# A change to a kernel

A Trainium2 kernel in Tile for eight cores. Each change is traced through the code before it is run; then its result is given, and at the end why.

## The inputs

From the reference program:

~~~python
D_MODEL = 1024
BATCH = 1
SEQ = 512
DEPTH = 2
HEAD_DIM = 64
BLOCK = 128
A_GROUPS = ((128, 1), (512, 4), (2048, 16))
A_HEADS = 8
A_TOTAL_HEADS = len(A_GROUPS) * A_HEADS
B_Q_HEADS = 8
B_KV_HEADS = 2
B_WINDOW = 128
C_HEADS = 8
C_Q_RANK = 256
C_KV_RANK = 128
C_NOPE = 64
C_ROPE = 32
C_V = 64
ROPE_BASE = 10000.0
REL_BUCKETS = 32
REL_MAX_DIST = 2048
N_REL_HEADS = A_TOTAL_HEADS + B_Q_HEADS
N_BRANCH = 3
BRANCH_WIDTH = 512
D_FF = 2816
CONV_WIDTH = 3
ALPHA = (2 * DEPTH) ** 0.25
BETA = (8 * DEPTH) ** -0.25
LN_EPS = 1e-5
RMS_EPS = 1e-6
NEG = -1e30
A_QKV_COLS = len(A_GROUPS) * 3 * A_HEADS * HEAD_DIM
B_Q_COLS = B_Q_HEADS * HEAD_DIM
B_KV_COLS = 2 * B_KV_HEADS * HEAD_DIM
C_DQ_COLS = C_Q_RANK
C_DKV_COLS = C_KV_RANK + C_ROPE
GATE_COLS = N_BRANCH * D_MODEL
D_IN = IN_SPLITS[-1] + GATE_COLS
kernel_name = "hybrid_dilated_swa_mla_convglu_block"
_drawn_inputs = setup_float32
def setup_float32(seed: int = 0) -> dict:
    key = jax.random.key(0)
    ks = jax.random.split(key, 20)
    f32 = jnp.float32
    nrm = lambda k, shape, scale: jax.random.normal(k, shape, f32) * scale
    return {
        'x': jax.random.normal(ks[0], (BATCH, SEQ, D_MODEL), f32),
        'rel_table': nrm(ks[1], (REL_BUCKETS, N_REL_HEADS), 0.2),
        'w_in': nrm(ks[2], (DEPTH, D_MODEL, D_IN), D_MODEL ** -0.5),
        'b_gate': nrm(ks[3], (DEPTH, GATE_COLS), 0.01),
        'sinks': nrm(ks[4], (DEPTH, B_Q_HEADS), 0.5),
        'q_norm_g': 1.0 + nrm(ks[5], (DEPTH, C_Q_RANK), 0.05),
        'kv_norm_g': 1.0 + nrm(ks[6], (DEPTH, C_KV_RANK), 0.05),
        'w_uq': nrm(ks[7], (DEPTH, C_Q_RANK, C_HEADS * (C_NOPE + C_ROPE)), C_Q_RANK ** -0.5),
        'w_ukv': nrm(ks[8], (DEPTH, C_KV_RANK, C_HEADS * (C_NOPE + C_V)), C_KV_RANK ** -0.5),
        'w_branch': nrm(ks[9], (DEPTH, N_BRANCH, BRANCH_WIDTH, D_MODEL), BRANCH_WIDTH ** -0.5 * BETA),
        'w_out': nrm(ks[10], (DEPTH, D_MODEL, D_MODEL), D_MODEL ** -0.5 * BETA),
        'ln1_g': 1.0 + nrm(ks[11], (DEPTH, D_MODEL), 0.05),
        'ln1_b': nrm(ks[12], (DEPTH, D_MODEL), 0.01),
        'w_ffn_up': nrm(ks[13], (DEPTH, D_MODEL, 2 * D_FF), D_MODEL ** -0.5),
        'conv_w': nrm(ks[14], (DEPTH, CONV_WIDTH, 2 * D_FF), CONV_WIDTH ** -0.5),
        'conv_b': nrm(ks[15], (DEPTH, 2 * D_FF), 0.01),
        'w_ffn_down': nrm(ks[16], (DEPTH, D_FF, D_MODEL), D_FF ** -0.5 * BETA),
        'ln2_g': 1.0 + nrm(ks[17], (DEPTH, D_MODEL), 0.05),
        'ln2_b': nrm(ks[18], (DEPTH, D_MODEL), 0.01),
    }
def setup_float32(seed=0):
    import zlib
    import numpy as np
    out = dict(_drawn_inputs(seed))
    spreads = {}
    factors = {'rel_table': 8.0,
     'b_gate': 8.0,
     'sinks': 8.0,
     'q_norm_g': 8.0,
     'kv_norm_g': 8.0,
     'w_uq': 2.96,
     'ln1_b': 3.887,
     'conv_b': 8.0,
     'ln2_b': 4.029}
    for name, (base, spread) in spreads.items():
        noise = np.random.default_rng([zlib.crc32(name.encode()), seed]).standard_normal(out[name].shape)
        drawn = base * np.exp(spread * noise) if base else spread * noise
        out[name] = __import__('jax').numpy.asarray(drawn.astype(out[name].dtype))
    for name, factor in factors.items():
        out[name] = (out[name] * factor).astype(out[name].dtype)
    return out
def setup_inputs():
    return {k: jnp.asarray(v).astype(jnp.bfloat16) for k, v in setup_float32(0).items()}
~~~

## The kernel

This version passes the check below. Parts that the changes do not touch are left out, as marked.

~~~python
import math
import ml_dtypes
import numpy as np
import concourse.bass as bass
from concourse import mybir
BF = mybir.dt.bfloat16
F32 = mybir.dt.float32
HF = mybir.dt.float16
A = mybir.AluOpType
AF = mybir.ActivationFunctionType
AX = mybir.AxisListType.X
G = [list(range(8))]
NEG = -1e30
ALPHA = 4.0 ** 0.25
# ... lines 15 to 25 left out
def _onehot():
    def block(n, valid, dist):
        d = np.arange(n) - 127
        oh = np.zeros((33, n), np.float32)
        ok = valid(d)
        b = _t5_bucket(np.maximum(dist(d), 0))
        for j in range(n):
            oh[b[j] if ok[j] else 32, j] = 1.0
        return oh
# ... lines 35 to 39 left out
def kernel(tc, ins, outs):
    nc = tc.nc
    bf = ml_dtypes.bfloat16
    pid = nc.partition_id()
    sync, vec, act, pool, pe = nc.sync, nc.vector, nc.scalar, nc.gpsimd, nc.tensor
# ... lines 45 to 55 left out
    cst_np = np.concatenate([ident_np, np.ones((128, 128), np.float32), perm_np.reshape(128, 512), causal_T, causal_Q,
                             np.full((128, 128), NEG, np.float32), 16.0 * ident_np], 1).astype(bf)
    cst_d = nc.inline_tensor(cst_np, name="cst_bf")
    oh_d = nc.inline_tensor(oh_np.astype(bf), name="cst_oh")
# ... lines 60 to 64 left out
    rope_k_d = nc.inline_tensor(rope_k, name="cst_rk")
    rope_q = np.concatenate([np.ones((64, 512), np.float32), np.concatenate([cos, cos], 1).T, np.concatenate([-sin, sin], 1).T], 0)
    rope_q_d = nc.inline_tensor(np.ascontiguousarray(rope_q), name="cst_rq")
    mask4_np = (p[:, None] % 4 == np.arange(4)[None, :]).astype(np.float32) / 16
    mask4_d = nc.inline_tensor(mask4_np, name="cst_m4")
    scratch = nc.dram_tensor("toep", [128, L], BF)
    with tc.sbuf_pool(name="cst", bufs=1) as cp, tc.sbuf_pool(name="wgt", bufs=1) as wp, \
            tc.sbuf_pool(name="sb", bufs=1) as sb, tc.psum_pool(name="ps", bufs=1) as pp:
        BUFS = {"a": 5, "o": 1, "g": 2}
        def psum(name, tag="a"):
            return pp.tile([128, 512], F32, name=name, tag=tag, bufs=BUFS[tag])
        def bcast(ap2, n):
            return ap2.unsqueeze(2).to_broadcast([ap2.shape[0], ap2.shape[1], n])
        def after(dma, ins):
            tc.add_manual_dep(dma.ins, ins.ins.name,
                              mybir.DependencyInfo(mybir.DependencyClass.Sync, mybir.DependencyReason.DATA), reason="load turn")
        def order(later, earlier):
            if later is not None and earlier is not None:
                tc.add_manual_dep(later.ins, earlier.ins.name,
                                  mybir.DependencyInfo(mybir.DependencyClass.NoSync, mybir.DependencyReason.DATA), reason="engine turn")
        cst = cp.tile([128, cst_np.shape[1]], BF, name="cst")
        sync.dma_start(out=cst[:, 0:256], in_=cst_d[:, 0:256])
        ident = cst[:, 0:128]
        ones = cst[:, 128:256]
        perm = cst[:, 256:768].rearrange("p (b i) -> p b i", b=4)
        cauT = cst[:, 768:896]
        cauQ = cst[:, 896:1024]
        negt = cst[:, 1024:1152]
        id16 = cst[:, 1152:1280]
        inv_n = cp.tile([128, 1], BF, name="inv_n")[:]
        vec.memset(inv_n, 1.0 / 1024.0)
        xnat = sb.tile([128, 4, 1024], BF, name="xnat", tag="ev")
# ... lines 97 to 106 stand in the diff
            for h in range(2):
                ld(out=t[:, 4 * h:4 * h + 4, :], in_=src[:, 4 * h:4 * h + 4, :])
            return t
        def load_in(l, js):
            src = ins["w_in"][l].rearrange("(k p) n -> p k n", p=128)
            a = lambda g, w: g * 1536 + w * 512 + pid * 64
            bq = 4608 + pid * 64
            bk = 5120 + (pid // 4) * 64
            bv = 5248 + (pid // 4) * 64
            wt = []
            cols = ((a(0, 0), a(1, 0)), (a(0, 1), a(1, 1)), (a(2, 0), bq), (a(2, 1), bk),
                                          (a(0, 2), bv), (a(1, 2), a(2, 2)))
            for j in js:
                c0, c1 = cols[j]
                t = wp.tile([128, 8, 128], BF, name=f"w_t{j}")
                ld(out=t[:, :, 0:64], in_=src[:, :, bass.ds(c0, 64)])
                ld(out=t[:, :, 64:128], in_=src[:, :, bass.ds(c1, 64)])
                wt.append(t)
            return wt
        def load_gate(l):
            src = ins["w_in"][l].rearrange("(k p) n -> p k n", p=128)
            wg = []
            for b in range(3):
                t = wp.tile([128, 8, 128], BF, name=f"w_g{b}")
                ld(out=t[:], in_=src[:, :, bass.ds(5792 + b * 1024 + pid * 128, 128)])
                wg.append(t)
            return wg
        def load_cu(l):
            wuq = wp.tile([128, 2, 128], BF, name="w_uq")
            ld(out=wuq[:, :, 0:96], in_=ins["w_uq"][l].rearrange("(k p) n -> p k n", p=128)[:, :, bass.ds(pid * 96, 96)])
            wukv = wp.tile([128, 128], BF, name="w_ukv")
            ld(out=wukv[:], in_=ins["w_ukv"][l][:, bass.ds(pid * 128, 128)])
            return wuq, wukv
        def load_br(l):
            wb = wp.tile([128, 3, 8, 128], BF, name="w_br")
            src = ins["w_branch"][l].rearrange("b (h d) n -> d b h n", d=64)
            for hf in range(2):
                for b in range(3):
                    ld(out=wb[64 * hf:64 * hf + 64, b, :, :], in_=src[:, b, :, bass.ds(pid * 128, 128)])
            wo = wp.tile([128, 8, 128], BF, name="w_o")
            ld(out=wo[:], in_=ins["w_out"][l].rearrange("(k p) n -> p k n", p=128)[:, :, bass.ds(pid * 128, 128)])
            return wb, wo
        def load_u(l):
            wu = wp.tile([128, 8, 704], BF, name="w_u")
            src = ins["w_ffn_up"][l].rearrange("(k p) n -> p k n", p=128)
            for h in range(2):
                ld(out=wu[:, :, 352 * h:352 * h + 352], in_=src[:, :, bass.ds(pid * 352 + 2816 * h, 352)])
            return wu
        def load_d(l):
            wd = wp.tile([128, 3, 1024], BF, name="w_d")
# ... lines 157 to 184 stand in the diff
        vec.memset(nhalf[:], -0.5)
# ... lines 186 to 212 stand in the diff
            for tb in range(4):
                pe.matmul(ps[:, 128 * tb:128 * tb + 128], lhsT=xnat[:, tb, 128 * k:128 * k + 128], rhs=ident,
                          start=(tb == 0), stop=(tb == 3), skip_group_check=True)
            if k % 2:
                vec.tensor_copy(xT[:, k, :], ps[:])
            else:
                act.copy(xT[:, k, :], ps[:])
        xres = sb.tile([128, 512], F32, name="xres", tag="xres")
        pool.tensor_copy(xres[:], xT[:, bass.ds(pid, 1), :].rearrange("p o t -> p (o t)"))
        rtb = cp.tile([33, 4, 128], BF, name="rtb")
        vec.tensor_copy(rtb[:], rt[:].unsqueeze(2).to_broadcast([33, 4, 128]))
        tv = cp.tile([128, L], BF, name="tv")
        for g in range(4):
            o0, o1 = int(oh_off[g]), int(oh_off[g + 1])
            ps = psum("ps_tv", "g")
            pe.matmul(ps[:, 0:o1 - o0], lhsT=rtb[:, g, :], rhs=oh[:, o0:o1], start=True, stop=True)
# ... lines 229 to 232 left out
        for g in range(4):
            t = cp.tile([128, widths[g]], BF, name=f"bT{g}")
            src = bass.AP(scratch[:, :].tensor, int(oh_off[g]) + 127, [[L - 1, 128], [1, widths[g]]])
            pool.dma_start(out=t[:], in_=src)
            bT.append(t)
        pm = cp.tile([128, 70], F32, name="pm")
        pmc = cp.tile([128, 48], F32, name="pmc")
        pmh = cp.tile([128, 6], F32, name="pmh")
        pmch = cp.tile([128, 48], F32, name="pmch")
        pmb = cp.tile([128, 64], BF, name="pmb")
        vgb = cp.tile([128, 2, 16, 2], BF, name="vgb")
        dgc = {}
        gbo = cp.tile([128, 2, 2, 2], F32, name="gbo")
        def diag(eng, l, hf):
            if l not in dgc:
                dgc[l] = cp.tile([128, 2, 9, 128], HF, name="dgc")
            c0 = 12 * (2 * l + hf)
            return eng.tensor_tensor(dgc[l][:, hf, :, :], ident.unsqueeze(1).to_broadcast([128, 9, 128]),
                              bcast((pmch if hf else pmc)[:, c0:c0 + 9], 128), op=A.mult)
        def corr_rows(dst, l, which, parts, turn_):
            ps = psum("ps_cr", "g")
            off = 0
            for w, c0, c1 in parts:
                for k in range(8):
                    i_ = pe.matmul(ps[0:2, off:off + c1 - c0], lhsT=vgb[:, which, 8 * l + k, :], rhs=w[:, k, c0:c1],
                              start=(k == 0), stop=(k == 7), skip_group_check=True)
                    order(i_, turn_)
                off += c1 - c0
            act.copy(dst, ps[0:2, 0:off])
        def params_a():
            ps = psum("ps_pm", "g")
            pe.matmul(ps[:, 0:70], lhsT=prA[:], rhs=ident[0:70, 0:70], start=True, stop=True)
            vec.tensor_copy(pm[:], ps[:, 0:70])
            vec.tensor_scalar(pmh[:], ps[:, 64:70], 0.5, None, op0=A.mult)
            vec.tensor_copy(pmb[:], ps[:, 0:64])
            for l in range(2):
                for w_ in range(2):
                    for i in range(2):
                        pool.tensor_copy(gbo[:, l, w_, i:i + 1], pm[:, bass.ds(pid + 32 * w_ + 16 * i + 8 * l, 1)])
            vec.tensor_copy(vgb[:, :, :, 0], pmb[:].rearrange("p (w s k) -> p w s k", w=2, s=2)[:, :, 0, :])
            vec.tensor_copy(vgb[:, :, :, 1], pmb[:].rearrange("p (w s k) -> p w s k", w=2, s=2)[:, :, 1, :])
        def params_b(turn_):
            ps = psum("ps_pm", "g")
            i_ = pe.matmul(ps[:, 0:48], lhsT=prB[:], rhs=ident[0:48, 0:48], start=True, stop=True)
            order(i_, turn_)
            vec.tensor_copy(pmc[:], ps[:, 0:48])
            vec.tensor_scalar(pmch[:], ps[:, 0:48], 0.5, None, op0=A.mult)
        col = lambda i: pm[:, i:i + 1]
        bQ = []
        def build_bq():
            for g in range(4):
                wide = widths[g] == 256
                t = cp.tile([128, 512 if wide else 128], BF, name=f"bQ{g}")
                ps = psum("ps_bq", "g")
                pe.matmul(ps[:, 0:128], lhsT=bT[g][:, 0:128], rhs=ident, start=True, stop=True)
                if wide:
                    pe.matmul(ps[:, 128:256], lhsT=bT[g][:, 128:256], rhs=ident, start=True, stop=True)
# ... lines 290 to 295 left out
                bQ.append(t)
        v0b = cp.tile([128, 4, 2, 65], HF, name="v0b")
        v12 = cp.tile([128, 4, 2, 65], HF, name="v12")
        vC = cp.tile([128, 4, 65], HF, name="vC")
# ... lines 300 to 302 left out
        cn = cp.tile([64, 512], F32, name="cn")
        vec.memset(cn[:], 0.0)
        def stat_bc(m, j):
            return m[:, j:j + 1].to_broadcast([128, 128])
        def layer(l, X, W, nxt):
            if l:
                w_c, w_t, w_g = W["c"], W["t"], W["g"]
                wuq, wukv = W["cu"]
                xT, rB, rst, msr = X["y"], X["rB"], X["rst"], X["msr"]
                crow = W["crow"]
            else:
                w_c, w_t, w_g, (wuq, wukv), (wb, wo), (wu, wd) = W
                xT, xres = X[0], (X[1], sb.tile([128, 512], F32, name="xg"))
            ev_c = sb.tile([128, 8, 8, 64], HF, name="ev_c", tag="ev")
            oev = [sb.tile([128, 8, 256], HF, name=f"oev{b}") for b in range(3)]
            osend = [sb.tile([128, 256], HF, name=f"osend{b}") for b in range(3)]
            csend = sb.tile([128, 8, 64], HF, name="csend")
            order(pool.tensor_copy(wuq[:, :, 96:112], wuq[:, :, 80:96]), X["pw"] if l else None)
            order(pool.tensor_copy(wuq[:, :, 112:128], wuq[:, :, 64:80]), X["pw"] if l else None)
            with tc.collective(replica_groups=G, shared_outs=[ev_c[:]] + [o[:] for o in oev], sems=4, stream="att") as cc:
                s_c, s_o = cc.sems[0], cc.sems[1:]
                xo = sb.tile([128, 8, 64], HF, name="xo")
# ... lines 325 to 359 stand in the diff
                    rk = ropek
                    for k in range(8):
                        vec.tensor_copy(xo[:, k, :], xT[:, k, bass.ds(pid * 64, 64)])
                        pe.matmul(pc[0:64, 0:416], lhsT=xo[:, k, :], rhs=w_c[:, k, :], start=(k == 0), stop=(k == 7))
                ps = pc
                ss = sb.tile([64, 2], F32, name="c_ss")
                junk = sb.tile([64, 256], BF, name="c_junk")
# ... lines 367 to 369 left out
                if l:
                    vec.tensor_scalar(ss[:], ss[:], rc[:, 1:2], 1e-6, op0=A.mult, op1=A.add)
# ... lines 372 to 374 left out
                if l:
                    vec.tensor_scalar(rs[:], rs[:], rc[:, 0:1], None, op0=A.mult)
                vec.scalar_tensor_tensor(cn[:, 0:256], ps[0:64, 0:256], rs[:, 0:1], gqk[:, l, 0:256], op0=A.mult, op1=A.mult)
                vec.scalar_tensor_tensor(cn[:, 256:384], ps[0:64, 256:384], rs[:, 1:2], gqk[:, l, 256:384], op0=A.mult, op1=A.mult)
                kr = sb.tile([64, 2, 32], F32, name="c_kr")
                vec.tensor_tensor(kr[:, 0, :], ps[0:64, 384:416], rk[:, 0:32], op=A.mult)
                vec.tensor_tensor(kr[:, 1, 0:16], ps[0:64, 400:416], rk[:, 32:48], op=A.mult)
                vec.tensor_tensor(kr[:, 1, 16:32], ps[0:64, 384:400], rk[:, 48:64], op=A.mult)
# ... lines 383 to 387 left out
                ps = psum("ps_ct", "o")
                for j in range(8):
                    pe.matmul(ps[:, 64 * j:64 * j + 64], lhsT=chl[:, j // 4, 128 * (j % 4):128 * (j % 4) + 128], rhs=ident[0:64, 0:64],
# ... lines 391 to 396 left out
                for j in range(4):
                    if not l:
                        pst_[j] = psum("ps_t")
                        for k in range(8):
                            pe.matmul(pst_[j][:], lhsT=w_t[j][:, k, :], rhs=xT[:, k, :], start=(k == 0), stop=(k == 7))
                    ps = pst_[j]
                    t = sb.tile([128, 512], HF, name=f"qk{j}")
                    if l:
                        vec.scalar_tensor_tensor(t[:], ps[:], 1.0 if j % 2 else 0.125, rB[:], op0=A.mult, op1=A.mult)
# ... lines 406 to 409 left out
                    qk.append(t)
                q01, k01, q2b, k2b = qk
                xr = xT[:].rearrange("p k (i r) -> p k r i", r=4)
                ps = psum("ps_v", "g")
                for tb in range(4):
                    for k in range(8):
                        pe.matmul(ps[:, 128 * tb:128 * tb + 128], lhsT=xT[:, k, 128 * tb:128 * tb + 128], rhs=w_t[4][:, k, :],
                                  start=(k == 0), stop=(k == 7 and not l))
                    if l:
                        pe.matmul(ps[:, 128 * tb:128 * tb + 128], lhsT=msr[:, 128 * tb:128 * tb + 128], rhs=crow[:, 928:1056], start=False, stop=True)
                vps = ps[:].rearrange("p (t w d) -> p t w d", t=4, w=2)
                if l:
                    vec.tensor_tensor(v0b[:, :, :, 0:64], vps, rst[:].unsqueeze(2).unsqueeze(3).to_broadcast([128, 4, 2, 64]), op=A.mult)
                else:
                    vec.tensor_copy(v0b[:, :, :, 0:64], vps)
                ps = psum("ps_v", "g")
                for r in range(4):
                    for k in range(8):
# ... lines 428 to 434 stand in the diff
                    vec.tensor_tensor(v12[:, :, :, 0:64], vps, rm[:].unsqueeze(2).unsqueeze(3).to_broadcast([128, 4, 2, 64]), op=A.mult)
                else:
                    act.copy(v12[:, :, :, 0:64], vps)
                if not l:
# ... lines 439 to 444 stand in the diff
                        ps = psum(name)
                        bias = bq[:] if hb == 0 else bq[:, 256:512].unsqueeze(1).to_broadcast([128, 2, 256])
                        pe.matmul(ps[:], lhsT=ident, rhs=bias, start=True, stop=False, skip_group_check=True)
                        for u in range(2):
                            qb = 2 * hb + u
                            lt = q[lo:lo + 64, 128 * qb:128 * qb + 128]
                            if qb == 0:
# ... lines 452 to 455 left out
                        out.append(ps)
                    return out
                def s_dil(q, k, lo, bq, name):
                    ps = psum(name)
                    pe.matmul(ps[:], lhsT=ident, rhs=bq[:].unsqueeze(1).to_broadcast([128, 4, 128]), start=True, stop=False, skip_group_check=True)
# ... lines 461 to 474 left out
                vec.tensor_tensor(m0x[:], bcast(m0[:], 4), mask4[:].unsqueeze(1).to_broadcast([128, 4, 4]), op=A.mult)
                psm = psum("ps_m", "o")
# ... lines 477 to 480 left out
                vec.scalar_tensor_tensor(mA[:], psm[:, 0:4], 16.0, mA[:], op0=A.mult, op1=A.max)
                nA = sb.tile([128, 4], HF, name="nA")
                vec.tensor_scalar(nA[:], mA[:], -1.0 / 16, None, op0=A.mult)
# ... lines 484 to 487 left out
                vec.tensor_scalar(mBb[:], mB[:], sink[:, l:l + 1], -1.0 / 16, op0=A.max, op1=A.mult)
                esB = sb.tile([128, 4], F32, name="esB")
                act.activation(esB[:], mBb[:], AF.Exp, scale=16.0, bias=sink[:, l:l + 1])
                cT = lambda j: ev_c[:, j, :, :].rearrange("p r t -> p (r t)")
                psq = psum("ps_cq")
# ... lines 493 to 499 left out
                vec.tensor_tensor(rq[:], psq[:], ropeq[:], op=A.mult)
                act.copy(qC[:], rq[:])
                vec.tensor_tensor(qCl[:], rq[:], qC[:], op=A.subtract)
                ps = psum("ps_ck")
# ... lines 504 to 509 left out
                ps = psum("ps_cv")
# ... lines 511 to 515 left out
                for qbs in ((3,), (0, 2), (1,)):
                    ps = psum("ps_sc")
                    off = 0
                    for i, qb in enumerate(qbs):
                        n = 128 * (qb + 1)
                        sc_ = pe.matmul(ps[:, off:off + n], lhsT=qC[:, 128 * qb:128 * qb + 128], rhs=kC[:, 0:n], start=(i == 0), stop=False, skip_group_check=True)
                        pe.matmul(ps[:, off + n - 128:off + n], lhsT=ident, rhs=cauQ, start=False, stop=True, skip_group_check=True)
                        off += n
                    off = 0
                    for qb in qbs:
                        n = 128 * (qb + 1)
                        vec.tensor_reduce(mC[:, qb:qb + 1], ps[:, off:off + n], axis=AX, op=A.max)
                        off += n
                nC = sb.tile([128, 4], HF, name="nC")
                vec.tensor_scalar(nC[:], mC[:], -1.0 / 16, None, op0=A.mult)
# ... lines 531 to 579 left out
                for kbs in ((0,), (1, 3), (2,)):
                    ps = psum("ps_pc")
                    t = sb.tile([128, 512], HF, name=f"pC{kbs[0]}")
                    off = 0
# ... lines 584 to 631 left out
                def cor_u(hf, turn_):
                    corr_rows(crow_u[:, 352 * hf:352 * hf + 352], l, 0, [(wu, 352 * hf, 352 * hf + 352)], turn_)
                if not l:
                    order(pool.tensor_scalar(xres[1][:], xres[0][:], gbo[:, 0, 0, 0:1], 2.0 * ALPHA, op0=A.mult, op1=A.mult), kdone)
                else:
                    X["resid"](kdone)
                    xres = X["xr"], X["xg"]
                ps = psum("ps_o", "o")
# ... lines 640 to 652 left out
                ps = psum("ps_o", "o")
# ... lines 654 to 660 left out
                for b in range(3):
                    ps = psum("ps_g", "g")
                    for k in range(8):
                        i_ = pe.matmul(ps[:], lhsT=w_g[b][:, k, :], rhs=xT[:, k, :], start=(k == 0), stop=(k == 7 and not l))
                        order(i_, pB_ if b else None)
                        gate_ = i_
                    t = sb.tile([128, 512], HF, name=f"th{b}")
                    gsrc = ps
                    if l:
                        pe.matmul(ps[:], lhsT=crow[:, 1184 + 128 * b:1312 + 128 * b], rhs=msr[:], start=False, stop=True)
                        gsrc = t
                        vec.tensor_tensor(t[:], ps[:], rB[:], op=A.mult)
                    act.activation(t[:], gsrc[:], AF.Tanh, scale=0.5, bias=pmh[:, 3 * l + b:3 * l + b + 1])
                    th.append(t)
# ... lines 675 to 678 left out
            for n_, b in enumerate((2, 0, 1)):
                pss = [psum("ps_b") for _ in range(2)]
# ... lines 681 to 685 left out
                for h in range(2):
                    vec.scalar_tensor_tensor(t[:, 256 * h:256 * h + 256], th[b][:, 256 * h:256 * h + 256], 1.0, pss[h][:, 0:256], op0=A.add, op1=A.mult)
                if n_ == 1:
                    vec.tensor_tensor(t[:], t[:], pr_[0][:], op=A.add)
                pr_.append(t)
# ... lines 691 to 700 left out
            for hf in range(2):
                order(diag(vec, l, hf), msd_)
# ... lines 703 to 705 left out
            N1 = norm(l, 0, mix, xres, 2.0 * ALPHA, 4e-5)
# ... lines 707 to 712 left out
            y1, rB1, msr1 = N1["y"], N1["rB"], N1["msr"]
            def mains(j, h, turn_=None):
                m = ms_[j]
                ps = up[j, h] = psum("ps_u")
                first = None
                for hf in range(2):
                    c0 = 352 * hf + 128 * j
# ... lines 720 to 726 stand in the diff
                    pe.matmul(ps[0:m, 256 * hf:256 * hf + 256], lhsT=crow_u[:, c0:c0 + m], rhs=msr1[:, 256 * h:256 * h + 256],
                              start=False, stop=True, skip_group_check=True)
                vec.tensor_tensor(U[j][0:m, :, 2 + 256 * h:258 + 256 * h], ps[0:m, :].rearrange("p (a t) -> p a t", a=2),
                                  rB1[0:m, 256 * h:256 * h + 256].unsqueeze(1).to_broadcast([m, 2, 256]), op=A.mult)
                return first
            def conv_glu(j, h):
                m = ms_[j]
                ps = psum("ps_k", "g")
                for hf in range(2):
                    for tap in range(3):
                        c0 = 256 * h + tap
                        pe.matmul(ps[0:m, 256 * hf:256 * hf + 256], lhsT=dgc[l][0:m, hf, 2 * tap + j if j < 2 else 6 + tap, 0:m], rhs=U[j][0:m, hf, c0:c0 + 256],
                                  start=(hf == 0 and tap == 0), stop=(tap == 2), skip_group_check=True)
                bg, bv = 24 * l + 9 + j, 24 * l + 21 + j
                tg = sb.tile([128, 256], HF, name="tg", tag=f"tg{(j + h) % 2}")
                gg = sb.tile([128, 256], HF, name="gg", tag=f"gg{(j + h) % 2}")
                act.activation(tg[0:m, :], ps[0:m, 0:256], AF.Tanh, scale=0.5, bias=pmch[0:m, bg:bg + 1])
# ... lines 744 to 756 stand in the diff
                hd.append(conv_glu(j, h))
            pdone = N1["pw"]
            if l == 0:
                nxt(first_u)
            N1["resid"](pdone)
            dev = [sb.tile([128, 8, 256], HF, name=f"dev{h}", tag=f"md{h}") for h in range(2)]
            P = [sb.tile([128, 8, 256], HF, name=f"P{h}", tag=f"oev{h}") for h in range(2)]
            with tc.collective(replica_groups=G, shared_outs=[d[:] for d in dev], sems=2, stream="dwn") as cc:
                for h in range(2):
                    sl = slice(256 * h, 256 * h + 256)
                    for m in range(8):
                        ps = psum("ps_d")
# ... lines 769 to 776 left out
            def down(h, ps):
                if l == 0 and h == 1:
                    cr = W1["crow"] = wp.tile([2, 1568], HF, name="crow")
                    corr_rows(cr[:, 0:416], 0, 1, [(W1["c"], 0, 416)], lastd)
                    corr_rows(cr[:, 416:672], 0, 1, [(w, 0, 128) for w in W1["t"][0:2]], lastd)
                for k in range(8):
                    pe.matmul(ps[:, 0:256], lhsT=ident, rhs=dev[h][:, k, :], start=(k == 0), stop=(k == 7))
            N2 = norm(l, 1, down, (N1["xr"], N1["xg"]), ALPHA, 1e-5)
            return N2
        def norm(l, which, part, xres, alpha, eps):
            last = l == 1 and which == 1
            yev = sb.tile([128, 8, 512], HF, name=f"yev{which}", tag="xT" if which else "ev")
# ... lines 789 to 792 left out
            sq = sb.tile([128, 512], BF, name="sq")
            with tc.collective(replica_groups=G, shared_outs=[yev[:], stev[0][:], stev[1][:]], sems=4, stream=f"ln{which}") as cc:
                for h in range(2):
                    sl = slice(256 * h, 256 * h + 256)
                    ps = psum("ps_y")
                    part(h, ps)
                    vec.scalar_tensor_tensor(yg[:, sl], ps[:, 0:256], gbo[:, l, which, 0:1], xg[:, sl], op0=A.mult, op1=A.add)
                    vec.scalar_tensor_tensor(yb[:, sl], xres[:, sl], alpha, ps[:, 0:256], op0=A.mult, op1=A.add)
                    inc = cc.remote_dma_broadcast_einops(yev[:, :, sl], yg[:, sl], remote_sem=cc.sems[h], repeat="R p f -> S p R f")
                    cc.wait_inc(cc.sems[h], inc, acquire=[yev[:, :, sl]])
                    act.activation(sq[:, sl], yb[:, sl], AF.Square)
                    pst = psum("ps_st", "o")
# ... lines 805 to 807 left out
                    for u in range(2):
                        tb = 2 * h + u
                        st1 = pe.matmul(pst[:, 2 + u:3 + u], lhsT=sq[:, 128 * tb:128 * tb + 128], rhs=inv_n, start=False, stop=True, skip_group_check=True)
                    st = sb.tile([128, 4], F32, name=f"st{h}")
                    vec.tensor_copy(st[:], pst[:, 0:4])
                    inc = cc.remote_dma_broadcast_einops(stev[h][:], st[:], remote_sem=cc.sems[2 + h], repeat="R p f -> S p R f")
                    cc.wait_inc(cc.sems[2 + h], inc, acquire=[stev[h][:]])
            rB = sb.tile([128, 512], HF, name=f"rB{which}")
# ... lines 816 to 822 stand in the diff
                vec.tensor_reduce(tot[:], stev[h][:].rearrange("p r c -> p c r"), axis=AX, op=A.add)
                var = sb.tile([128, 2], F32, name=f"var{h}")
                vec.tensor_tensor(var[:], tot[:, 0:2], tot[:, 0:2], op=A.mult)
                vec.tensor_tensor(var[:], tot[:, 2:4], var[:], op=A.subtract)
                vec.tensor_scalar(var[:], var[:], 0.0, eps, op0=A.max, op1=A.add)
                msd = sb.tile([128, 2, 2], HF, name=f"msd{h}")
                vec.tensor_scalar(msd[:, :, 0], tot[:, 0:2], -1.0, None, op0=A.mult)
                rh = sb.tile([128, 2], HF, name=f"rh{h}")
                pw = pool.tensor_tensor(rh[:], var[:], nhalf[:, 0:2], op=A.pow)
                vec.tensor_tensor(msd[:, :, 1], var[:], rh[:], op=A.mult)
# ... lines 833 to 839 stand in the diff
                psb = psum("ps_bm", "g")
                for u in range(2):
                    bc[h] = pe.matmul(psb[:, 128 * u:128 * u + 128], lhsT=stat_bc(rh, u), rhs=ident, start=(u == 0), stop=True, skip_group_check=True)
                act.copy(rB[:, sl], psb[:, 0:256])
                for u in range(2):
# ... lines 845 to 851 stand in the diff
                tt = sb.tile([128, 512], F32, name="xrt", tag="rq")
                order(pool.tensor_tensor(tt[:], yb[:], nmuB[:], op=A.add), turn_)
                pool.tensor_tensor(tt[:], tt[:], rB[:], op=A.mult)
                pool.tensor_scalar(xr[:], tt[:], gb[:, 0:1], gb[:, 1:2], op0=A.mult, op1=A.add)
                xg_ = sb.tile([128, 512], F32, name="xg")
                gn, al = (gbo[:, 1, 0, 0:1], 2.0 * ALPHA) if which else (gbo[:, l, 1, 0:1], ALPHA)
                pool.tensor_scalar(xg_[:], xr[:], gn, al, op0=A.mult, op1=A.mult)
                N["xr"], N["xg"] = xr, xg_
            N["resid"] = resid
            return N
        W = (w_c, w_t, w_g, w_cu, w_br, w_ff)
        W1 = {}
        def load_mid(ins_):
            turn[0] = ins_
            W1["c"], W1["t"], W1["g"], W1["cu"], W1["u"] = load_c(1), load_in(1, range(6)), load_gate(1), load_cu(1), load_u(1)
# ... lines 867 to 869 left out
        N = layer(0, (xT, xres), W, load_mid)
        N = layer(1, N, W1, load_late)
        on = sb.tile([128, 4, 1024], BF, name="xout", tag="ev")
        for tb in range(4):
            for hf in range(2):
                ps = psum("ps_f")
                for k in range(4):
                    pe.matmul(ps[:, 128 * k:128 * k + 128], lhsT=N["y"][:, 4 * hf + k, 128 * tb:128 * tb + 128], rhs=ident,
                              start=(k == 0), stop=False, skip_group_check=True)
                pe.matmul(ps[:], lhsT=N["msr"][:, 128 * tb:128 * tb + 128], rhs=gbrow[:, 512 * hf:512 * hf + 512],
                          start=False, stop=True, skip_group_check=True)
                o_, r_ = on[:, tb, 512 * hf:512 * hf + 512], N["rst"][:, tb:tb + 1]
                if hf:
                    vec.tensor_scalar(o_, ps[:], r_, None, op0=A.mult)
# ... lines 884 to 886 left out
~~~

## The check

Each version is built for the chip and then run in the instruction-level simulator with its race detector on. The run must end, and the outputs must be finite and agree with the reference within bounds. A version can fail by a data race, a semaphore race, a deadlock, NaN or inf, wrong values, a read of memory that it has not written, or a refusal by the build. The simulator fills memory that was never written with NaN and refuses most reads of bytes that still belong to an earlier tile. Tile gives a tile its slot at its first write; tiles of one tag take their slots in the order in which the code first writes them, while other ready work may be reordered; a deadlock over slots is found when the kernel is built. The race detector takes semaphore waits and drains, with what follows from them, as order. Queue order serves between TensorE's matmuls and transposes, except in the row-tile case below; on another engine it does not order a compute instruction's write after an earlier compute instruction's read, whatever the distance. It also counts as data races, when nothing orders them, two engines on one PSUM bank and 32-partition quadrant, reads included; two matmuls from different row tiles of one tiling mode into one bank and quadrant; and two Pool instructions in which different Q7 cores both read or both write the same 16 partitions, the cores being counted from each operand's start partition. A wait on an engine's compute instruction covers its earlier compute instructions. Most reads of SBUF or PSUM bytes last written under another tensor's name are refused, padding included.

## Change 1, to the kernel above

~~~diff
--- before.py
+++ after.py
@@ -97,10 +97,18 @@
         for tb in range(4):
             sync.dma_start(out=xnat[:, tb, :], in_=ins["x"][0, 128 * tb:128 * tb + 128, :])
         turn = [None]
+        rate = [0]
         def ld(**kw):
             d = sync.dma_start(**kw)
             if turn[0] is not None:
                 after(d, turn[0])
+            weave(rate[0])
+        smalls = []
+        def small(**kw):
+            smalls.append(kw)
+        def weave(n):
+            for _ in range(min(n, len(smalls))):
+                sync.dma_start(**smalls.pop(0))
         def load_c(l):
             t = wp.tile([128, 8, 416], BF, name="w_c")
             src = ins["w_in"][l, :, 5376:5792].rearrange("(k p) n -> p k n", p=128)
@@ -157,28 +165,25 @@
             ld(out=wd[:, 0:2, :], in_=ins["w_ffn_down"][l][bass.ds(pid * 352, 256), :].rearrange("(k p) n -> p k n", p=128))
             ld(out=wd[0:96, 2, :], in_=ins["w_ffn_down"][l][bass.ds(pid * 352 + 256, 96), :])
             return wd
+        ropek = cp.tile([64, 64], F32, name="ropek")
+        small(out=ropek[:], in_=rope_k_d[bass.ds(pid * 64, 64), :])
+        gqk = cp.tile([64, 2, 384], BF, name="gqk")
+        for l in range(2):
+            small(out=gqk[:, l, 0:256], in_=ins["q_norm_g"][l].unsqueeze(0).to_broadcast([64, 256]))
+            small(out=gqk[:, l, 256:384], in_=ins["kv_norm_g"][l].unsqueeze(0).to_broadcast([64, 128]))
         rt = cp.tile([33, 4], BF, name="rt")
         vec.memset(rt[32:33, :], NEG)
         for g in range(4):
-            act.dma_start(out=rt[0:32, g:g + 1], in_=ins["rel_table"][:, bass.ds(g * 8 + pid, 1)])
+            small(out=rt[0:32, g:g + 1], in_=ins["rel_table"][:, bass.ds(g * 8 + pid, 1)])
         oh = cp.tile([33, L], BF, name="oh")
-        act.dma_start(out=oh[:], in_=oh_d[:, :])
-        ropek = cp.tile([64, 64], F32, name="ropek")
-        act.dma_start(out=ropek[:], in_=rope_k_d[bass.ds(pid * 64, 64), :])
-        gqk = cp.tile([64, 2, 384], BF, name="gqk")
-        for l in range(2):
-            act.dma_start(out=gqk[:, l, 0:256], in_=ins["q_norm_g"][l].unsqueeze(0).to_broadcast([64, 256]))
-            act.dma_start(out=gqk[:, l, 256:384], in_=ins["kv_norm_g"][l].unsqueeze(0).to_broadcast([64, 128]))
-        w_c = load_c(0)
-        act.dma_start(out=cst[:, 256:1280], in_=cst_d[:, 256:1280])
-        w_t = load_in(0, range(6))
-        w_cu = load_cu(0)
+        small(out=oh[:], in_=oh_d[:, :])
+        small(out=cst[:, 256:1280], in_=cst_d[:, 256:1280])
         mask4 = cp.tile([128, 4], F32, name="mask4")
-        act.dma_start(out=mask4[:], in_=mask4_d[:, :])
+        small(out=mask4[:], in_=mask4_d[:, :])
         ropeq = cp.tile([128, 512], F32, name="ropeq")
-        act.dma_start(out=ropeq[:], in_=rope_q_d[:, :])
+        small(out=ropeq[:], in_=rope_q_d[:, :])
         sk_b = cp.tile([128, 2], BF, name="sk_b")
-        act.dma_start(out=sk_b[:], in_=ins["sinks"][:, bass.ds(pid, 1)].rearrange("l o -> (l o)").unsqueeze(0).to_broadcast([128, 2]))
+        small(out=sk_b[:], in_=ins["sinks"][:, bass.ds(pid, 1)].rearrange("l o -> (l o)").unsqueeze(0).to_broadcast([128, 2]))
         sink = cp.tile([128, 2], F32, name="sink")
         vec.tensor_copy(sink[:], sk_b[:])
         nhalf = cp.tile([128, 4], F32, name="nhalf")
@@ -186,27 +191,34 @@
         prA = cp.tile([70, 128], BF, name="prA")
         prB = cp.tile([48, 128], BF, name="prB")
         pool.memset(prB[:], 0.0)
-        w_g = load_gate(0)
         for l in range(2):
-            act.dma_start(out=prA[64 + 3 * l:67 + 3 * l, :],
+            small(out=prA[64 + 3 * l:67 + 3 * l, :],
                            in_=ins["b_gate"][l].rearrange("(b c) -> b c", b=3)[:, bass.ds(pid * 128, 128)])
         for i, k in enumerate(("ln1_g", "ln1_b", "ln2_g", "ln2_b")):
-            act.dma_start(out=prA[16 * i:16 * i + 16, :], in_=ins[k].rearrange("l (k p) -> (l k) p", p=128))
+            small(out=prA[16 * i:16 * i + 16, :], in_=ins[k].rearrange("l (k p) -> (l k) p", p=128))
         for l in range(2):
             for h in range(2):
                 off = pid * 352 + 2816 * h
                 r0 = 12 * (2 * l + h)
                 cw = ins["conv_w"][l]
-                act.dma_start(out=prB[r0:r0 + 6, :], in_=cw[:, bass.ds(off, 256)].rearrange("a (t p) -> a t p", t=2))
-                act.dma_start(out=prB[r0 + 6:r0 + 9, 0:96], in_=cw[:, bass.ds(off + 256, 96)])
+                small(out=prB[r0:r0 + 6, :], in_=cw[:, bass.ds(off, 256)].rearrange("a (t p) -> a t p", t=2))
+                small(out=prB[r0 + 6:r0 + 9, 0:96], in_=cw[:, bass.ds(off + 256, 96)])
                 cb = ins["conv_b"][l, bass.ds(off, 352)]
-                act.dma_start(out=prB[r0 + 9:r0 + 11, :], in_=cb[0:256].rearrange("(t p) -> t p", p=128))
-                act.dma_start(out=prB[r0 + 11:r0 + 12, 0:96], in_=cb[256:352].unsqueeze(0))
+                small(out=prB[r0 + 9:r0 + 11, :], in_=cb[0:256].rearrange("(t p) -> t p", p=128))
+                small(out=prB[r0 + 11:r0 + 12, 0:96], in_=cb[256:352].unsqueeze(0))
         gbrow = cp.tile([2, 1024], BF, name="gbrow")
-        act.dma_start(out=gbrow[0:1, :], in_=ins["ln2_g"][1].unsqueeze(0))
-        act.dma_start(out=gbrow[1:2, :], in_=ins["ln2_b"][1].unsqueeze(0))
+        small(out=gbrow[0:1, :], in_=ins["ln2_g"][1].unsqueeze(0))
+        small(out=gbrow[1:2, :], in_=ins["ln2_b"][1].unsqueeze(0))
+        w_c = load_c(0)
+        rate[0] = 1
+        w_t = load_in(0, range(6))
+        rate[0] = 2
+        w_cu = load_cu(0)
+        w_g = load_gate(0)
+        rate[0] = 4
         w_br = load_br(0)
         w_ff = (load_u(0), load_d(0))
+        weave(len(smalls))
         xT = sb.tile([128, 8, 512], HF, name="xT", tag="xT")
         for k in range(8):
             ps = psum("ps_x")
@@ -325,35 +337,43 @@
                 pc = psum("ps_c", "a" if l else "o")
                 pst_ = [psum("ps_t") for _ in range(4)] if l else [None] * 4
                 if l:
-                    for h in range(2):
-                        if h:
-                            vec.tensor_copy(xo[:], xT[:, :, bass.ds(pid * 64, 64)])
-                            own = sb.tile([2, 64], HF, name="own")
-                            vec.tensor_copy(own[:], msr[:, bass.ds(pid * 64, 64)])
-                            rown = sb.tile([1, 64], HF, name="rown")
-                            vec.tensor_copy(rown[:], rB[0:1, bass.ds(pid * 64, 64)])
-                            for k in range(8):
-                                pe.matmul(pc[0:64, 0:416], lhsT=xo[:, k, :], rhs=w_c[:, k, :], start=(k == 0), stop=False, skip_group_check=True)
-                            c_ = pe.matmul(pc[0:64, 0:416], lhsT=own[:], rhs=crow[:, 0:416], start=False, stop=True, skip_group_check=True)
-                            corr_rows(crow[:, 672:1184], 0, 1, [(w, 0, 128) for w in W["t"][2:6]], c_)
-                            corr_rows(crow[:, 1184:1568], 0, 1, [(w, 0, 128) for w in W["g"]], c_)
-                            prm = psum("ps_rm", "g")
-                            for r in range(4):
-                                pe.matmul(prm[:, r:r + 1], lhsT=rB[0:1, :].rearrange("p (i r) -> p r i", r=4)[:, r, :], rhs=ones[0:1, 0:1],
-                                          start=(r == 0), stop=True, skip_group_check=True)
-                            pe.matmul(prm[0:64, 4:5], lhsT=rown[:], rhs=ones[0:1, 0:1], start=False, stop=True, skip_group_check=True)
-                            rm = sb.tile([128, 4], F32, name="rm")
-                            rc = sb.tile([64, 2], F32, name="rc")
-                            vec.tensor_copy(rc[:, 0:1], prm[0:64, 4:5])
-                            vec.tensor_copy(rm[:], prm[:, 0:4])
-                            vec.tensor_tensor(rc[:, 1:2], rc[:, 0:1], rc[:, 0:1], op=A.mult)
-                            rk = sb.tile([64, 64], F32, name="rk")
-                            vec.tensor_scalar(rk[:], ropek[:], rc[:, 0:1], None, op0=A.mult)
-                        for j in range(4):
-                            for k in range(8):
-                                i_ = pe.matmul(pst_[j][:, 256 * h:256 * h + 256], lhsT=w_t[j][:, k, :], rhs=xT[:, k, 256 * h:256 * h + 256],
-                                          start=(k == 0 and h == 0), stop=False, skip_group_check=True)
-                                order(i_, c_ if h else None)
+                    def t_half(j, h, turn_=None):
+                        for k in range(8):
+                            i_ = pe.matmul(pst_[j][:, 256 * h:256 * h + 256], lhsT=w_t[j][:, k, :], rhs=xT[:, k, 256 * h:256 * h + 256],
+                                           start=(k == 0 and h == 0), stop=False, skip_group_check=True)
+                            order(i_, turn_)
+                        return i_
+                    t_half(0, 0)
+                    t_half(1, 0)
+                    t_half(2, 0, X["rw"][0])
+                    th0_ = t_half(3, 0, X["rw"][0])
+                    vec.tensor_copy(xo[:], xT[:, :, bass.ds(pid * 64, 64)])
+                    for k in range(8):
+                        i_ = pe.matmul(pc[0:64, 0:416], lhsT=xo[:, k, :], rhs=w_c[:, k, :], start=(k == 0), stop=False, skip_group_check=True)
+                        order(i_, th0_)
+                    order(X["rw"][1], i_)
+                    t1_ = t_half(0, 1, X["rw"][1])
+                    own = sb.tile([2, 64], HF, name="own")
+                    vec.tensor_copy(own[:], msr[:, bass.ds(pid * 64, 64)])
+                    rown = sb.tile([1, 64], HF, name="rown")
+                    vec.tensor_copy(rown[:], rB[0:1, bass.ds(pid * 64, 64)])
+                    c_ = pe.matmul(pc[0:64, 0:416], lhsT=own[:], rhs=crow[:, 0:416], start=False, stop=True, skip_group_check=True)
+                    order(c_, t1_)
+                    prm = psum("ps_rm", "g")
+                    for r in range(4):
+                        pe.matmul(prm[:, r:r + 1], lhsT=rB[0:1, :].rearrange("p (i r) -> p r i", r=4)[:, r, :], rhs=ones[0:1, 0:1],
+                                  start=(r == 0), stop=True, skip_group_check=True)
+                    rm_ = pe.matmul(prm[0:64, 4:5], lhsT=rown[:], rhs=ones[0:1, 0:1], start=False, stop=True, skip_group_check=True)
+                    rm = sb.tile([128, 4], F32, name="rm")
+                    rc = sb.tile([64, 2], F32, name="rc")
+                    vec.tensor_copy(rc[:, 0:1], prm[0:64, 4:5])
+                    vec.tensor_copy(rm[:], prm[:, 0:4])
+                    vec.tensor_tensor(rc[:, 1:2], rc[:, 0:1], rc[:, 0:1], op=A.mult)
+                    rk = sb.tile([64, 64], F32, name="rk")
+                    vec.tensor_scalar(rk[:], ropek[:], rc[:, 0:1], None, op0=A.mult)
+                    for j in range(1, 4):
+                        t3_ = t_half(j, 1, rm_)
+                    corr_rows(crow[:, 672:1184], 0, 1, [(w, 0, 128) for w in W["t"][2:6]], t3_)
                     for j in range(4):
                         pe.matmul(pst_[j][:], lhsT=crow[:, 416 + 128 * j:544 + 128 * j], rhs=msr[:], start=False, stop=True, skip_group_check=True)
                 else:
@@ -428,7 +448,7 @@
                         pe.matmul(ps[:, 128 * r:128 * r + 128], lhsT=xr[:, k, r, :], rhs=w_t[5][:, k, :],
                                   start=(k == 0), stop=(k == 7 and not l))
                     if l:
-                        pe.matmul(ps[:, 128 * r:128 * r + 128], lhsT=msr[:].rearrange("p (i r) -> p r i", r=4)[:, r, :], rhs=crow[:, 1056:1184],
+                        v_ = pe.matmul(ps[:, 128 * r:128 * r + 128], lhsT=msr[:].rearrange("p (i r) -> p r i", r=4)[:, r, :], rhs=crow[:, 1056:1184],
                                   start=False, stop=True)
                 vps = ps[:].rearrange("p (t w d) -> p t w d", t=4, w=2)
                 if l:
@@ -439,6 +459,8 @@
                     build_bq()
                     params_a()
                 mod4 = lambda t, lo: t[lo:lo + 64, :].rearrange("p (i r) -> p r i", r=4)
+                if l:
+                    corr_rows(crow[:, 1184:1568], 0, 1, [(w, 0, 128) for w in W["g"]], v_)
                 def s_band(q, k, lo, bq, name):
                     out = []
                     for hb in range(2):
@@ -720,7 +742,7 @@
                     for k in range(8):
                         i_ = pe.matmul(ps[0:m, 256 * hf:256 * hf + 256], lhsT=wu[:, k, c0:c0 + m], rhs=y1[:, k, 256 * h:256 * h + 256],
                                        start=(hf == 0 and k == 0), stop=False, skip_group_check=True)
-                        order(i_, turn_)
+                        order(i_, turn_ if hf or h else None)
                         first = first or i_
                 for hf in range(2):
                     c0 = 352 * hf + 128 * j
@@ -744,13 +766,13 @@
                 act.activation(gg[0:m, :], ps[0:m, 0:256], AF.Identity, bias=pmc[0:m, bg:bg + 1])
                 vec.scalar_tensor_tensor(gg[0:m, :], tg[0:m, :], 1.0, gg[0:m, :], op0=A.add, op1=A.mult)
                 return vec.scalar_tensor_tensor(hT[j][0:m, 256 * h:256 * h + 256], ps[0:m, 256:512], pmch[0:m, bv:bv + 1], gg[0:m, :], op0=A.add, op1=A.mult)
-            bc0, bc1 = N1["bc"]
+            bc0, bc1 = N1["rw"]
             mains(0, 0)
-            mains(1, 0)
-            first_u = mains(2, 0, bc0)
-            mains(0, 1)
+            mains(1, 0, bc0)
+            first_u = mains(2, 0)
+            mains(0, 1, bc1)
             hd = [conv_glu(0, 0)]
-            mains(1, 1, bc1)
+            mains(1, 1)
             hd.append(conv_glu(1, 0))
             mains(2, 1)
             for j, h in ((2, 0), (0, 1), (1, 1), (2, 1)):
@@ -816,7 +838,7 @@
             nmuB = sb.tile([128, 512], HF, name="nmuB")
             rst = sb.tile([128, 4], F32, name=f"rst{which}")
             msr = sb.tile([2, 512], HF, name=f"msr{which}")
-            bc = [None, None]
+            bc, rw = [None, None], [None, None]
             for h in range(2):
                 sl = slice(256 * h, 256 * h + 256)
                 tot = sb.tile([128, 4], F32, name=f"tot{h}")
@@ -833,7 +855,7 @@
                 vec.tensor_copy(rst[:, 2 * h:2 * h + 2], rh[:])
                 psr = psum("ps_row", "o")
                 for u in range(2):
-                    pe.matmul(psr[0:2, 128 * u:128 * u + 128], lhsT=msd[:, u, :], rhs=ident, start=(u == 0), stop=True, skip_group_check=True)
+                    rw[h] = pe.matmul(psr[0:2, 128 * u:128 * u + 128], lhsT=msd[:, u, :], rhs=ident, start=(u == 0), stop=True, skip_group_check=True)
                 vec.tensor_copy(msr[:, sl], psr[0:2, 0:256])
                 if last:
                     continue
@@ -845,7 +867,7 @@
                     pe.matmul(psb[:, 256 + 128 * u:384 + 128 * u], lhsT=msd[:, u, 0:1].to_broadcast([128, 128]), rhs=ident,
                               start=False, stop=True, skip_group_check=True)
                 act.copy(nmuB[:, sl], psb[:, 256:512])
-            N = dict(y=yev, rB=rB, rst=rst, msr=msr, bc=bc, pw=pw, st1=st1)
+            N = dict(y=yev, rB=rB, rst=rst, msr=msr, bc=bc, rw=rw, pw=pw, st1=st1)
             def resid(turn_):
                 gb = gbo[:, l, which, :]
                 xr = sb.tile([128, 512], F32, name="xr", tag="xres" if which else "x1r")
~~~

### Trace

1. Hunks in order.
 - Hunk 1 adds `rate`, `smalls`, `small`, which stores keyword arguments, and `weave(n)`, which issues stored loads; `ld` now ends with `weave(rate[0])`.
 - Hunk 2 turns the `act.dma_start` loads of ropek, gqk, rt, oh, cst, mask4, ropeq and sk_b into `small(...)`, and takes `load_c(0)`, `load_in`, `load_cu` out of this place.
 - Hunk 3 does the same for prA, prB and gbrow, then runs the weight loads at rates 0, 1, 2 and 4 and ends with `weave(len(smalls))`.
 - Hunk 4 reorders the layer 1 matmuls into pst_, pc and prm (tags a, g), with NoSync edges through `X["rw"]`.
 - Hunks 5 and 6 name `v_` and move the gate correction rows after it.
 - Hunks 7 and 8 change the turns in `mains`.
 - Hunks 9 to 11 record `rw[h]` and put it in N.

2. Deferral. `small` runs only `smalls.append(kw)`, so no instruction is created at that line. A DMA exists only once `weave` pops it. The stored loads in order: ropek 1, gqk 4 (total 5), rt 4 (9), oh (10), cst (11), mask4 (12), ropeq (13), sk_b (14), prA 2 and 4 (20), prB 4 x 4 (36), gbrow 2 (38). Rate 1 with the 12 loads of `load_in` pops entries 1 to 12. Rate 2 with `load_cu`'s 2 loads pops 13 to 16, and the 3 of `load_gate` pop 17 to 22. Rate 4 with `load_br`'s 7 loads pops up to 28, more than the 16 left. All 38 are issued, and the closing `weave` has nothing to do. No load is lost.

3. Does every reader of these tiles come after the pop in the code? The readers are taken one at a time.
 - rt is read by `vec.tensor_copy(rtb[:], rt[:]...)`, after the weight loads. Its row 32 memset is a different partition from the DMA's rows 0:32, so every byte has a writer.
 - oh is read by the ps_tv matmuls and prA by `params_a`; both come later. prA rows 0:64 and 64:70 are all covered.
 - `pool.memset(prB[:], 0.0)` precedes the pops, so zero then data remains the traced order.
 - cst columns 256:1280 are first used in the layer or in left-out lines; columns 0:256, holding ident and ones, still load at once.
 - sk_b is read by `vec.tensor_copy(sink[:], sk_b[:])`. This unchanged context line stands directly after `small(out=sk_b[:], ...)` and `sink = cp.tile(...)`. At that point `load_c(0)` has not run, `rate[0]` is 0 and no `weave` has popped anything.

4. The last reader followed. sk_b is entry 14. Its DMA is created by the first `ld` of `load_cu(0)`, in hunk 3, far below the copy. When `vec.tensor_copy(sink[:], sk_b[:])` is traced, sk_b has no writer in the history. The dependency tracker works on accesses in the order they are traced, so no read-after-write edge can be made. The later DMA sees an earlier reader, which makes it write-after-read: the DMA is held until the copy has read. So the order is not merely loose; it is fixed the wrong way round.

5. Could another write supply the bytes? sk_b is a `cp` tile under its own name, with no memset. The earlier `ld` calls are absent and the xnat loads write another tile. `sink` has no other writer in the printed lines. The copy therefore reads 128 x 2 bf16 values that nothing has written. The simulator holds NaN there, and a tile gets its slot only at its first write, which this read precedes. If it went on, `sink` would feed `mBb` through max and the exponential's bias in `esB`; the read itself comes first.

6. Is the kind of failure open? A read of a tile whose first write is still to come may be refused during the build, or may reach the simulator as a read of unwritten bytes. Both are a read of memory that was never written; NaN in an output would only follow from it.

7. Hunk 4, slots. Tag a has 5 buffers: pst_[0..3] and pc make 5. The first writes are pst 0, 1, 2, 3, then pc, and the previous ps_y tiles are released after yg, yb are formed. pst_ halves use `start` only at h=0, k=0; the PSUM page has `first_mm` clear the whole bank, so h=1 columns find clear bits and overwrite. That is sound accumulation. prm uses one start in its bank; column 4 follows on clear bits.

8. Hunk 4, a cycle? `order(X["rw"][1], i_)` makes the h=1 row matmul wait for the last pc matmul, which was traced later. i_ needs xo, which needs yev, w_c, and `th0_`; th0_ needs rw[0]. None needs rw[1], msr's second half or rB. The msr copy on VectorE follows rw[1], while the xo copy is ready earlier and may be placed before it. psr for h=1 (tag o) needs only psr for h=0 to be emptied. The graph has no cycle in the printed lines; how the builder takes an edge to a later-traced instruction is not shown.

9. Hunks 5 to 8. crow 1184:1568 is written by corr_rows after `v_` and read by the gates of layer 1, later in the code. `v_` is set under `if l` and used under `if l`. c_ reads crow 0:416, made by `down`. In `mains`, j=1, h=0 with turn rw[0] orders only hf=1, and j=0, h=1 waits on rw[1]; both are earlier instructions. `bc` remains assigned and harmless. Later `ld` calls find `smalls` empty, so `min(4, 0)` issues nothing.

10. Weighing. The one certain fault is the copy of sk_b into sink before the deferred load is issued; it holds on every schedule, because the traced order itself is inverted, and it sits in the prologue. The forward edge to rw[1] is a lesser doubt and comes later. The forecast is a failure by a read of never-written memory, with NaN as the next likeliest name for it.

Verdict before the run: it reads memory that it has not written, or goes out of bounds (chance of passing: 3 in 100).

### Result

The version read memory that it had not written, or went out of bounds.

~~~text
concourse.bass_interp.WorkerFailure: Worker process crashed during simulation: 1 (exit code 1), 2 (exit code 1), 3 (exit code 1), 4 (exit code 1), 6 (exit code 1), 8 (exit code 1)
Worker 1 raised RuntimeError: Attempt to read data for sbuf tensor sk_b_129 (id: 15) accessed memory that's uninitialized
(The other workers' errors are in this exception's `raised`, and on stderr.)
~~~

## Trying a fix

Steps 3 to 5 of the trace found it: `sk_b_129` is the tile `sk_b`, whose load is stored entry 14 and is not issued when the copy into `sink` is traced. The copy needs a place after the closing `weave(len(smalls))`; no other printed reader precedes its load.

~~~diff
--- before.py
+++ after.py
@@ -186,5 +186,4 @@
         small(out=sk_b[:], in_=ins["sinks"][:, bass.ds(pid, 1)].rearrange("l o -> (l o)").unsqueeze(0).to_broadcast([128, 2]))
         sink = cp.tile([128, 2], F32, name="sink")
-        vec.tensor_copy(sink[:], sk_b[:])
         nhalf = cp.tile([128, 4], F32, name="nhalf")
         vec.memset(nhalf[:], -0.5)
@@ -220,4 +219,5 @@
         w_ff = (load_u(0), load_d(0))
         weave(len(smalls))
+        vec.tensor_copy(sink[:], sk_b[:])
         xT = sb.tile([128, 8, 512], HF, name="xT", tag="xT")
         for k in range(8):
~~~

After the closing `weave`, every stored load is in the traced order, so the copy reads `sk_b` behind its DMA, and `sink` is still filled before `layer` uses it. No tile or load is added. The failing version had already reached the simulator, so its build accepted the edge `order(X["rw"][1], i_)`. What remains open is a race or wrong values in the reordered layer 1 matmuls, which the early stop hid; the printed accumulation order looks sound. Chance of passing: 87 in 100.

The patched version passed the check.

The pass confirms that the copy's place was the fault, and that the reordered layer 1 matmuls bring no failure in the check. The hunks were run together only, so none is proven alone; the patched version was not run on a chip. The patch cures the fault and keeps the whole change. All it gives up is the copy's early place: `sink` is now filled behind the last queued load in the code.

## Why change 1 failed

An instruction exists, and can order a later reader, only from the line that issues it; `small` issues nothing, as its one line `smalls.append(kw)` shows. Before the change, `act.dma_start(out=sk_b[:], ...)` stood ahead of the copy in the code and so gave it a writer to wait for. A chip would be harmed too: by the code, `sink` would take whatever bytes SBUF held, and it feeds `mBb` and `esB` (not run).

The trace in hindsight. Step 4 decided it, on step 3's finding that the unchanged copy of `sk_b` precedes every pop; the recount of the stored loads agrees with both. The result settles step 6's doubt: the build let the read through and the simulator reported it. The patched version keeps step 8's forward edge `order(X["rw"][1], i_)`, whose handling by the builder step 8 left open, and its pass shows no fault from it. Step 3 left the left-out readers of `cst` columns 256:1280 uninspected; the pass shows no fault there either.

To carry over. When loads are changed from issued at once to queued for later, find for each queued load the first reader of the bytes that it writes, unchanged context lines included, and check that the pop that issues the load comes before it in the code.
